# A change to a kernel

A Trainium2 kernel in raw Bass. Each change is traced through the code before it is run; then its result is given, and at the end why.

## The inputs

From the reference program:

~~~python
D_MODEL = 1024
BATCH = 1
SEQ = 128
DEPTH = 2
DEC_BATCH = 1
DEC_SEQ = 512
PAST_LEN = 128
GRID_W = 64
HEAD_DIM = 64
N_Q_HEADS = 8
N_KV_HEADS = 2
Q_PER_KV = N_Q_HEADS // N_KV_HEADS
ATTN_W = N_Q_HEADS * HEAD_DIM
KV_W = N_KV_HEADS * HEAD_DIM
WINDOW = 128
BLOCK = 128
ATTN_SCALE = 0.125
ROPE_THETA = 10000.0
NEG = -1e30
RWKV_HEADS = 4
RWKV_W = RWKV_HEADS * HEAD_DIM
DECAY_RANK = 64
ICLR_RANK = 64
GATE_RANK = 128
SHIFT_WIDTH = 3
DECAY_SCALE = 0.6065306597126334
GN_EPS = 64e-5
RWKV_IN_W = 3 * RWKV_W + GATE_RANK + 2 * DECAY_RANK + 2 * ICLR_RANK
RWKV_SPLITS = (RWKV_W, 2 * RWKV_W, 3 * RWKV_W, 3 * RWKV_W + GATE_RANK,
               3 * RWKV_W + GATE_RANK + 2 * DECAY_RANK)
FNET_GROUPS = 4
FNET_W = FNET_GROUPS * HEAD_DIM
MIX_W = ATTN_W + RWKV_W + FNET_W
IN_W = ATTN_W + 2 * KV_W + RWKV_IN_W + FNET_W
IN_SPLITS = (ATTN_W, ATTN_W + KV_W, ATTN_W + 2 * KV_W, ATTN_W + 2 * KV_W + RWKV_IN_W)
D_FF = -(-8 * D_MODEL // (3 * 256)) * 256
RMS_EPS = 1e-6
~~~

The reference program's inputs, by name, type and shape:

~~~text
x_prompt: float32 [1, 128, 1024]
x_sample: float32 [1, 512, 1024]
cache_k: float32 [1, 2, 128, 2, 64]
cache_v: float32 [1, 2, 128, 2, 64]
state_rwkv: float32 [1, 2, 2, 4, 64, 64]
c: float32 [1, 1024]
c_ctx: float32 [1024]
w_ada: float32 [2, 1024, 6144]
b_ada: float32 [2, 6144]
norm_mix_g: float32 [2, 1024]
norm_ffn_g: float32 [2, 1024]
w_in: float32 [2, 1024, 2176]
w_out: float32 [2, 1024, 1024]
attn_sink: float32 [2, 8]
rwkv_shift_w: float32 [2, 3, 1152]
rwkv_w0: float32 [2, 2, 256]
rwkv_w_up: float32 [2, 2, 64, 256]
rwkv_a0: float32 [2, 2, 256]
rwkv_a_up: float32 [2, 2, 64, 256]
rwkv_g_up: float32 [2, 128, 256]
rwkv_k_k: float32 [2, 256]
rwkv_k_a: float32 [2, 256]
rwkv_r_k: float32 [2, 4, 64]
rwkv_ln_g: float32 [2, 256]
rwkv_ln_b: float32 [2, 256]
ffn_w_in: float32 [2, 1024, 5632]
ffn_w_out: float32 [2, 2816, 1024]
norm_final_g: float32 [1024]
~~~

## The kernel

This version passes the check below. Parts that the changes do not touch are left out, as marked.

~~~python
import math
import numpy as np
import concourse.bass as bass
from concourse import mybir
from contextlib import ExitStack
D = 1024
NC_ = 128
NL = 512
T = NL + NC_
DEPTH = 2
KT = D // 128
DFF = 2816
# ... lines 13 to 56 left out
def ready_counts():
    tot, out = [0] * SLOTS, []
    for i, (_, kind, _) in enumerate(CHUNKS):
# ... lines 60 to 74 left out
UNITS = split_units()
# ... lines 76 to 180 left out
def build(nc, I, O):
# ... lines 182 to 188 left out
    with ctx:
# ... lines 190 to 207 left out
        mats = sb("mats", [128, 9, 128])
# ... lines 209 to 258 left out
        ident, swapm, onesD, ones64, mean64 = (mats[:, i, :] for i in range(5))
# ... lines 260 to 317 left out
        PS = ctx.enter_context(nc.psum_tensor("PS", [128, 8, 512], f32))
        ps = [PS[:, i, :] for i in range(8)]
# ... lines 320 to 342 left out
        mrow_sb = sig("mrow_sb", 12)
        mcol_ps = sig("mcol_ps", 12)
# ... lines 345 to 407 left out
        def unit_weights(l, u):
            _, ck, g, nk = UNITS[u]
# ... lines 410 to 424 left out
        def _(e):
            e.dma_start(crow[0:8, :], I["c"][0].rearrange("(a p) -> a p", p=128)).then_inc(ld_const, 16)
            e.dma_start(crow[8:16, :], I["c_ctx"].rearrange("(a p) -> a p", p=128)).then_inc(ld_const, 16)
            e.dma_start(mats[:, :, :], I["t_mats"]).then_inc(ld_const, 16)
# ... lines 429 to 523 left out
        def _(e):
# ... lines 525 to 573 left out
                                        I["state_rwkv"][0, l, d, 2 * t + g]).then_inc(ld_state[t](16), 16)
                def by_r_and_rate(t):
                    e.wait_ge(exps_ready.sem, exps_ready.upto(l, t + 1))
                    taken(e, l, ("kinv", t))
                    rb = ush[:, t:t + 1, :].to_broadcast([128, 2, T])
                    kb = rate[t].unsqueeze(1).to_broadcast([128, 2, T])
                    H, A_, R_, K_, B_ = row_of[t]
                    nc.gpsimd.tensor_tensor(H[:, R_:R_ + 2, :], H[:, R_:R_ + 2, :], rb, MUL)
                    nc.gpsimd.tensor_tensor(H[:, A_:A_ + 2, :], H[:, A_:A_ + 2, :], kb, MUL).then_inc(ar_done(), 1)
                state_in(0)
                by_r_and_rate(0)
                state_in(1)
                e.wait_ge(fin_sb.sem, fin_sb.upto(l, 1))
                for t in range(2):
                    for d in range(2):
                        for g in range(2):
                            e.dma_start(O["new_s"][0, l, d, 2 * t + g],
                                        stout[:, t, d, 64 * g:64 * g + 64]).then_inc(fin_st(16), 16)
                for u in range(NPROJ, FFN0):
                    weight_low(u)
                e.wait_ge(fin_st.sem, fin_st.upto(l, 128))
                e.wait_ge(kv_stored.sem, kv_stored.upto(l, 32))
                for u in range(FFN0, NUNIT):
                    weight_low(u)
        @block.tensor
        def _(e):
            mm = nc.tensor.matmul
            tr = nc.tensor.transpose
            e.wait_ge(ld_const, 16 * 3)
            tr(ps[6][:, 0:16], crow, ident[0:16, 0:16]).then_inc(xT_ps, 1)
            for t in range(5):
                e.wait_ge(ld_x[t], 16)
                for g in range(2):
                    n = 2 * t + g
                    if n >= 2:
                        e.wait_ge(xT_sb, n - 1)
                    for k in range(4):
                        last = tr(ps[4 + n % 2][:, 128 * k:128 * k + 128],
                                  xin[:, t, 512 * g + 128 * k:512 * g + 128 * k + 128], ident)
                    last.then_inc(xT_ps, 1)
            e.wait_ge(c_ready, 4)
            e.wait_ge(xT_sb, 10)
            def quarters(out, w, k, n, v):
                for c in range(4):
                    last = mm(out[32 * c:32 * c + 32, 0:QW], w, v[:, QW * c:QW * c + QW], start=(k == 0), stop=(k == n - 1))
                return last
            def spread(lat, cx, v):
                for at, n, c in ((0, QW, 0), (QW, QW, 1), (2 * QW, QW, 2), (3 * QW, NL - 3 * QW, 3), (NL, NC_, 3)):
                    w = mats[:, 5 + c, :]
                    out = cx[:, at - NL:at - NL + n] if at >= NL else lat[:, at:at + n]
                    last = mm(out, w, v[:, at - QW * c:at - QW * c + n], start=True, stop=True)
                return last
            for l in range(DEPTH):
                def begin(name):
                    i, lat, cx = acc_item(name)
                    e.wait_ge(acc_free[i % 2].sem, acc_free[i % 2].upto(l, i // 2))
                    return lat, cx
                def chunk(name, of=None):
                    n = CHUNK_AT[(l if of is None else of,) + name]
                    e.wait_ge(w_ready[n % SLOTS], READY[n])
                    return ring[:, n % SLOTS, :]
                def both(lat, cx, w, k, n, v):
                    mm(lat[:, :], w, v[:, 0:NL], start=(k == 0), stop=(k == n - 1))
                    return mm(cx[:, 0:NC_], w, v[:, NL:T], start=(k == 0), stop=(k == n - 1))
                def norm_part(la, which, k):
                    e.wait_ge(sq_ready.sem, sq_ready.upto(la, which * KT + k + 1))
                    done = sq_used if k < KT - 1 else nsum_ready
                    quarters(ps[5], onesD[:, 0:32], k, KT, sq[:, k % 2, :]).then_inc(
                        done(), 1)
                def last_part(k):
                    e.wait_ge(sq_ready.sem, sq_ready.upto(DEPTH, k + 1))
                    for at, c0, step in ((0, 0, 128), (128, NL, 0)):
                        for c in range(4):
                            last = mm(ps[5][32 * c:32 * c + 32, at:at + 128], onesD[:, 0:32],
                                      sq[:, k % 2, c0 + step * c:c0 + step * c + 128],
                                      start=(k == 0 and at == 0), stop=(k == KT - 1), skip_group_check=True)
                    last.then_inc((sq_used if k < KT - 1 else nsum_ready).sem, 1)
                    if k >= 1:
                        e.wait_ge(xo_sb, k)
                    for t in range(5):
# ... lines 654 to 659 stand in the diff
                    spread(lat, cx, rot[:, 0:QW]).then_inc(acc_ready(), 1)
                def ada_half(i, la):
                    if i >= 4 and i % 2 == 0:
                        e.wait_ge(mrow_sb.sem, mrow_sb.upto(la, i // 2 - 1))
                    bank = ps[6 + i // 2 % 2]
                    w = chunk(("ada", i), la)[:, 0:2048].rearrange("p (k c) -> p k c", k=KT)
                    at = 256 * (i % 2)
                    for k in range(KT):
                        c = 32 * (k % 4)
                        last = mm(bank[c:c + 32, at:at + 256], csil[:, k, :], w[:, k, :],
                                  start=(k < 4), stop=(k >= KT - 4))
                    last.then_inc(ada_done(), 1)
                def ada_rows(j):
                    ada_half(2 * j, l)
                    ada_half(2 * j + 1, l)
                def ada_cols(j, la):
                    e.wait_ge(mrow_sb.sem, mrow_sb.upto(la, j + 1))
                    bank = ps[4] if j < 4 else ps[5]
                    for g in range(4):
                        mt = 4 * j + g
                        last = mm(bank[:, 2 * mt:2 * mt + 2], mrow[:, 128 * g:128 * g + 128], pick[:, :],
                                  start=True, stop=True)
                    last.then_inc(mcol_ps(), 1)
                def unit(u, order, total, first=0):
                    name, ck, g, nk = UNITS[u]
                    if first == 0:
                        begin(name)
                        e.wait_ge(wl_ready.sem, wl_ready.upto(l, u + 1))
                    i, lat, cx = acc_item(name)
                    which = 0 if u < NPROJ else 1
                    hi, lo = ((in_hi, in_lo) if which == 0 else (h_hi, h_lo)) if nk == KT else (hid_hi, hid_lo)
                    if name[0] == "out":
                        hi, lo = row_hi, row_lo
                    w_hi, w_lo = unit_weights(l, u)[2:]
                    for n, (k, p) in enumerate(order, first):
                        if u in (0, FFN0) and p == 0:
                            e.wait_ge(h_ready.sem, h_ready.upto(l, which * KT + k + 1))
                        if u in (0, FFN0) and p == 2:
                            e.wait_ge(hl_ready.sem, hl_ready.upto(l, which * KT + k + 1))
                        if name[:2] == ("f2", 0) and p == 0:
                            e.wait_ge(hid_split.sem, hid_split.upto(l, FH * name[2] + k + 1))
                        if u == NPROJ and p == 0:
                            e.wait_ge(row_high.sem, row_high.upto(l, ROW_AT[k] + 1))
                        if u == NPROJ and p == 2:
                            e.wait_ge(row_low.sem, row_low.upto(l, ROW_AT[k] + 1))
                        w = (w_lo if p == 1 else w_hi)[:, k, :]
                        v = (lo[:, ROW_LO[k], :] if lo is row_lo else lo[:, k, :]) if p == 2 else (
                            hi[k] if hi is row_hi else hi[:, k, :])
                        mm(lat[:, 0:TH], w, v[:, 0:TH], start=(n == 0), stop=(n == total - 1))
                        last = mm(cx[:, 0:TH], w, v[:, TH:T], start=(n == 0), stop=(n == total - 1))
                    if first + len(order) == total:
                        last.then_inc(acc_ready(), 1)
                def first_two(u):
                    on_high = [(k, p) for k in range(KT) for p in (0, 1)]
                    on_low = [(k, 2) for k in range(KT)]
                    unit(u, on_high, 3 * KT)
                    unit(u + 1, on_high, 3 * KT)
                    unit(u, on_low, 3 * KT, len(on_high))
                    unit(u + 1, on_low, 3 * KT, len(on_high))
                def whole(u):
                    nk = UNITS[u][3]
                    unit(u, [(k, p) for k in range(nk) for p in range(3)], 3 * nk)
                if l == 0:
                    ada_rows(0)
                    ada_rows(1)
                    ada_cols(0, l)
                    for k in range(KT):
                        norm_part(0, 0, k)
                    ada_cols(1, l)
                e.wait_ge(ld_prow.sem, ld_prow.upto(l, ld_prow.per))
                lat, cx = begin(("small", 0))
                tr(lat[:, 0:NPR], prow[:, :], ident[0:NPR, 0:NPR]).then_inc(acc_ready(), 1)
                if l == 0:
                    ada_rows(2)
                    ada_rows(3)
                    ada_cols(2, l)
                    ada_cols(3, l)
                def swap(r):
# ... lines 738 to 744 stand in the diff
                    whole(UNIT_OF[("rw", m)])
                    if m % 2 == 0:
                        ada_cols(3 + m // 2, l)
                    if m % 2 == 1 or m == 8:
                        ada_rows(4 + m // 2)
                whole(UNIT_OF[("q", 0)])
                ada_cols(8, l)
                whole(UNIT_OF[("q", 1)])
                swap(0)
                ada_rows(9)
                whole(UNIT_OF[("q", 2)])
                ada_cols(9, l)
                swap(1)
                whole(UNIT_OF[("q", 3)])
                swap(2)
                ada_rows(10)
                whole(UNIT_OF[("k", 0)])
                ada_cols(10, l)
                swap(3)
                whole(UNIT_OF[("v", 0)])
                swap(4)
                ada_rows(11)
                whole(UNIT_OF[("fn", 0)])
                ada_cols(11, l)
                lat, cx = begin(("kvT", 0))
                taken(e, l, ("v", 0))
                for t in range(4):
                    tr(lat[:, 128 * t:128 * t + 128], KK[:, 128 * t:128 * t + 128], ident)
                tr(cx[:, 0:128], KK[:, NL:T], ident)
                tr(cx[:, 128:256], kt[:, NL:T], ident).then_inc(acc_ready(), 1)
                lat, cx = begin(("ckT", 0))
                e.wait_ge(ld_par.sem, ld_par.upto(l, ld_par.per))
                tr(lat[:, 0:128], ckv[:, 0, :], ident).then_inc(acc_ready(), 1)
                whole(UNIT_OF[("fn", 1)])
                def lora_rows(kind, t):
                    which, src = {"w": (0, 7), "a": (1, 8)}[kind]
                    for d in range(2):
                        lat, cx = begin((kind, t, d))
                        both(lat, cx, lora[64 * d:64 * d + 64, which, 128 * t:128 * t + 128], 0, 1,
                             ush[64 * d:64 * d + 64, src, :]).then_inc(acc_ready(), 1)
                def ft1(t):
                    lat, cx = begin(("ft1", t))
                    for f in range(2):
                        last = mm(lat[:, 256 * f:256 * f + 256], uf[:, f, 128 * t:128 * t + 128], tx_[:, 256:512],
                                  start=True, stop=True)
                    last.then_inc(acc_ready(), 1)
                def ft2(f):
                    lat, cx = begin(("ft2", f))
                    if f == 0:
                        taken(e, l, ("ft1", 3))
                        taken(e, l, ("ft1", 4))
                    for t in range(4):
                        mm(lat[:, :], Z[:, t, 256 * f:256 * f + 128], tc_[:, 512 * t:512 * t + 512],
                           start=(t == 0), stop=False)
                        mm(lat[:, :], Z[:, t, 256 * f + 128:256 * f + 256], ts_[:, 512 * t:512 * t + 512],
                           start=False, stop=(t == 3))
                    mm(cx[:, 0:128], Z[:, 4, 256 * f:256 * f + 128], tx_[:, 0:128], start=True, stop=False)
                    mm(cx[:, 0:128], Z[:, 4, 256 * f + 128:256 * f + 256], tx_[:, 128:256],
                       start=False, stop=True).then_inc(acc_ready(), 1)
                e.wait_ge(lora_in.sem, lora_in.upto(l, 1))
                lora_rows("w", 0)
                lora_rows("a", 0)
                taken(e, l, ("fn", 0))
                taken(e, l, ("fn", 1))
                tx_ = chunk(("dftx", 0))
                ft1(0)
                ft1(1)
                for t in range(2):
                    lat, cx = begin(("kk", t))
                    e.wait_ge(kk_sq.sem, kk_sq.upto(l, t + 1))
                    quarters(lat, ones64[:, 48:80], 0, 1, rate_sq[t]).then_inc(acc_ready(), 1)
                for t in range(2, 5):
                    ft1(t)
                for t in range(2):
                    lat, cx = begin(("bonus", t))
                    e.wait_ge(rk_prod.sem, rk_prod.upto(l, t + 1))
                    both(lat, cx, ones64, 0, 1, bon[t]).then_inc(acc_ready(), 1)
                for t in range(2):
                    lat, cx = begin(("kinv", t))
                    e.wait_ge(kk_inv.sem, kk_inv.upto(l, t + 1))
# ... lines 825 to 830 left out
                def attention(first, last_pair, items_before):
                    for q_ in range(2):
                        e.wait_ge(acc_free[q_].sem, acc_free[q_].upto(l, (items_before + 1 - q_) // 2))
                    def scores(m):
# ... lines 835 to 838 left out
                        for kind, t, nt in key_runs(b):
                            w = 128 * nt
                            for g in range(2):
                                r = slice(64 * g, 64 * g + 64)
                                src = kcT[r, :] if kind == "cache" else kt[r, 128 * t:128 * t + w]
                                last = mm(ps[2 * (m % 2) + g][:, at:at + w], qt[r, j, 128 * b:128 * b + 128], src,
# ... lines 845 to 847 left out
                    def transposes(m):
                        b, j = ATT[m]
                        for g in range(2):
# ... lines 851 to 854 left out
                            for c in range(len(key_tiles(b))):
                                last = tr(ps[4 + g][:, 128 * c:128 * c + 128], Pm[:, m % 3, g, 1 + 128 * c:129 + 128 * c],
                                          ident)
                            last.then_inc(pt_ps(), 1)
                    def values(m):
# ... lines 860 to 865 left out
                        for c, (kind, t) in enumerate(tiles):
                            for g in range(2):
                                v = (ckv[:, 1, 64 * g:64 * g + 64] if kind == "cache"
                                     else vtok[:, 128 * t + 64 * g:128 * t + 64 * g + 64])
                                mm(bank[64 * g:64 * g + 64, 0:128], v, PT[:, m % 4, c, g, :],
                                   start=(c == 0), stop=(c == len(tiles) - 1))
                        e.wait_ge(den_diag.sem, den_diag.upto(l, m + 1))
                        for g in range(2):
                            last = mm(bank[64 * g:64 * g + 64, 128:256], ones[:, :], dg[:, m % 2, g, :],
# ... lines 875 to 890 left out
                def state_in(ht):
                    e.wait_ge(ld_state[ht].sem, ld_state[ht].upto(l, 64))
                    for d in range(2):
                        tr(ps[7][:, 64 * d:64 * d + 64], s0in[0:64, d, :], ident[0:64, 0:64]).then_inc(s0_ps(), 1)
                def recurrence(first, last_group, items_before, pairs_before):
# ... lines 896 to 898 left out
                    def token_tiles(g, n):
# ... lines 900 to 907 left out
                        tr(b0[:, 256:384], H[:, A_ + d, c], ident)
                        tr(b0[:, 384:512], H[:, K_ + d, c], ident)
                        tr(b1[:, 256:384], H[:, B_ + d, c], ident)
                        tr(b1[:, 384:512], ush[:, 4 + ht, c], ident).then_inc(tok_ps(), 1)
                    tiled = 0
                    for g in range(first, last_group):
# ... lines 914 to 922 left out
                        if g == 3:
                            for ht in range(2):
                                for d in range(2):
                                    last = tr(ps[6][0:64, 256 * ht + 128 * d:256 * ht + 128 * d + 128],
                                              St[ht][:, d, 0, :], ident)
# ... lines 928 to 933 left out
                        for n, (p, ht, d, t) in enumerate(group):
# ... lines 935 to 938 left out
                            for hd, hs, ck, cs, c in tiles:
                                mm(ps[2 * p + hd][cs, 256:320], H[hs, A_ + d, c], H[hs, B_ + d, c],
                                   start=True, stop=True)
                            for hd, hs, ck, cs, c in tiles:
                                mm(ps[2 * p + hd][cs, 0:128], H[hs, K_ + d, c], H[hs, d:d + 3:2, c],
                                   start=True, stop=True)
                            for hd, hs, ck, cs, c in tiles:
                                last = mm(ps[2 * p + hd][cs, 128:256], H[hs, B_ + d, c], H[hs, d:d + 3:2, c],
# ... lines 947 to 949 left out
                        for n, (p, ht, d, t) in enumerate(group):
# ... lines 951 to 953 left out
                            for hd, ck, cs in halves:
                                mm(b1[cs, 64 * hd:64 * hd + 64], T0[p][cs, hd, :], eye64[cs, :],
                                   start=(hd == 0), stop=False, skip_group_check=True)
                            for hd, ck, cs in halves:
                                last = mm(b1[cs, 128 + 64 * hd:192 + 64 * hd], eye64[cs, :], T0[p][cs, hd, :],
# ... lines 959 to 961 left out
                        for lv in range(1, 6):
                            at = 5 * base + (lv - 1) * ng
                            for n, (p, ht, d, t) in enumerate(group):
                                e.wait_ge(xy_sb.sem, xy_sb.upto(l, gx + (lv - 1) * ng + n + 1))
                                for hd, ck, cs in halves:
                                    last = mm(ps[2 * p][cs, 64 * hd:64 * hd + 64], LP[p][cs, hd, BA, :],
                                              XY[p][cs, 2 + hd, :], start=True, stop=True)
                                last.then_inc(p1_ps(), 1)
                            for n, (p, ht, d, t) in enumerate(group):
                                e.wait_ge(p1_sb.sem, p1_sb.upto(l, at + n + 1))
                                b1 = ps[2 * p + 1]
                                for hd, ck, cs in halves:
                                    mm(b1[cs, 64 * hd:64 * hd + 64], P1[p][cs, hd, :], XY[p][cs, hd, :],
                                       start=False, stop=(lv == 5), skip_group_check=True)
                                for hd, ck, cs in halves:
                                    at_x = slice(128 + 64 * hd, 192 + 64 * hd)
                                    if lv < 5:
                                        last = mm(b1[cs, at_x], XY[p][cs, hd, :], P1[p][cs, hd, :],
                                                  start=False, stop=(lv == 4), skip_group_check=True)
                                    else:
                                        last = mm(b1[cs, at_x], LP[p][cs, hd, KA, :],
                                                  TOK[p][cs, tV, 64 * hd:64 * hd + 64], start=True, stop=True)
                                last.then_inc(xy_ps(), 1)
                        for n, (p, ht, d, t) in enumerate(group):
                            e.wait_ge(xy_sb.sem, xy_sb.upto(l, gx + 5 * ng + n + 1))
                            for hd, ck, cs in halves:
                                last = mm(ps[2 * p][cs, 128 * hd:128 * hd + 128], XY[p][cs, hd, :],
                                          a_and_w1(p, cs, hd), start=True, stop=True)
                            last.then_inc(ug_ps(), 1)
                        for n, (p, ht, d, t) in enumerate(group):
# ... lines 992 to 994 left out
                            for o, hd, b, r, ho in quads:
                                mm(b[o, 0:128], UG[p][r, hd, 0, :], b_and_br(p, r, hd), start=True, stop=True)
                            for o, hd, b, r, ho in quads:
                                mm(b[o, 128:192], TOK[p][r, tK, ho], TOK[p][r, tV, ho], start=True, stop=False)
                            for o, hd, b, r, ho in quads:
                                mm(b[o, 128:192], TOK[p][r, tB, ho], UG[p][r, hd, 1, :], start=False, stop=True)
                            for o, hd, b, r, ho in quads:
                                mm(b[o, 192:256], TOK[p][r, tV, ho], LP[p][r, hd, KR, :], start=True, stop=False,
                                   skip_group_check=True)
                            for o, hd, b, r, ho in quads:
                                last = mm(b[o, 192:256], UG[p][r, hd, 1, :], LP[p][r, hd, BR, :], start=False,
# ... lines 1006 to 1008 left out
                        order = y_order(group)
                        for i, (p, ht, d, t, hf, ck) in enumerate(chain_steps(group)):
                            n = [q[0] for q in group].index(p)
                            e.wait_ge(qmn_sb.sem, qmn_sb.upto(l, base + n + 1))
                            slot, need = PLAN[(ht, g, d, ck)]
                            if need is None and g == CTX_GROUP:
                                e.wait_ge(ctx_zero.sem, ctx_zero.upto(l, 1))
                            elif need is None:
                                e.wait_ge(s0_sb.sem, s0_sb.upto(l, 2 * ht + d + 1))
                            else:
                                e.wait_ge(st_sb.sem, st_sb.upto(l, need))
                            if needs_state(ck, d):
                                for o in rows_of:
                                    last = mm(ps[2 * p + 1 - hf][o, 256:320], MN[o, p, 0, hf, :], St[ht][o, d, slot, :],
                                              start=False, stop=True, skip_group_check=True)
                                last.then_inc(st_ps(), 1)
                                nchain[0] += 1
                            for o in rows_of:
                                last = mm(ps[2 * p + hf][o, 192:256], St[ht][o, d, slot, :], Qt[p][o, hf, :],
                                          start=False, stop=True, skip_group_check=True)
                            seen[p] = seen.get(p, 0) + 1
                            if seen[p] == 2:
                                last.then_inc(y_ps(), 1)
                            if g in (0, 3) and i in (4, 5):
                                n = i - 4
                                assert GROUPS[g + 1][n][0] == order[n][0]
                                e.wait_ge(y_sb.sem, y_sb.upto(l, base + n + 1))
                                token_tiles(g + 1, n)
                                tiled = n + 1
                    e.wait_ge(st_sb.sem, st_sb.upto(l, nchain[0]))
                    e.wait_ge(y_sb.sem, y_sb.upto(l, len(GROUPS[0]) * last_group))
                recurrence(0, CTX_GROUP, ITEM_AT[("out", 0)], NATT_A)
                attention(NATT_A, NATT, ITEM_AT[("out", 0)])
                recurrence(CTX_GROUP, len(GROUPS), ITEM_AT[("out", 0)], NATT)
                ahead = l + 1 if l + 1 < DEPTH else None
                def post_begin(name):
                    i, lat, cx = post_item(name)
                    if i >= 2:
                        e.wait_ge(post_free[i % 2].sem, post_free[i % 2].upto(l, i // 2))
                    return lat, cx
                early = [(k, p) for k in ROW_EARLY for p in range(3)]
                late = [(k, p) for k in ROW_LATE for p in range(3)]
                n0, n1 = 9, 6
                for t in range(2):
                    lat, cx = post_begin(("mean", t))
                    both(lat, cx, mean64, 0, 1, ush[:, 2 + t, :]).then_inc(post_ready(), 1)
                unit(NPROJ, early[:n0], 3 * KT)
                for t in range(2):
                    lat, cx = post_begin(("var", t))
                    e.wait_ge(ysq_ready.sem, ysq_ready.upto(l, t + 1))
                    quarters(lat, mean64[:, 48:80], 0, 1, e01[:, t, :]).then_inc(post_ready(), 1)
                unit(NPROJ, early[n0:], 3 * KT, n0)
                unit(NPROJ + 1, early[:n1], 3 * KT)
                for t in range(2):
                    lat, cx = post_begin(("vinv", t))
                    e.wait_ge(var_inv.sem, var_inv.upto(l, t + 1))
                    spread(lat, cx, e01[:, t, 0:QW]).then_inc(post_ready(), 1)
                unit(NPROJ + 1, early[n1:], 3 * KT, n1)
                for t in range(2):
                    lat, cx = post_begin(("g", t))
                    both(lat, cx, lora[:, 2, 128 * t:128 * t + 128], 0, 1, ush[:, 6, :]).then_inc(post_ready(), 1)
                post_taken(e, l, ("g", 0))
                post_taken(e, l, ("g", 1))
                if ahead:
                    ada_half(0, ahead)
                    ada_half(1, ahead)
                unit(NPROJ, late, 3 * KT, len(early))
                unit(NPROJ + 1, late, 3 * KT, len(early))
                for m in range(2, KT):
                    unit(NPROJ + m, early + late, 3 * KT)
                    norm_part(l, 1, m - 2)
                    if ahead and m == 3:
                        ada_cols(0, ahead)
                        ada_half(2, ahead)
                        ada_half(3, ahead)
                    if ahead and m == 5:
                        ada_cols(1, ahead)
                        ada_half(4, ahead)
                        ada_half(5, ahead)
                norm_part(l, 1, KT - 2)
# ... lines 1089 to 1098 stand in the diff
                for u in range(FFN0 + 2, NUNIT):
                    name = UNITS[u][0]
                    whole(u)
                    if name[0] == "f2" and name[2] == 1 and name[1] > 0:
                        if ahead:
                            norm_part(ahead, 0, name[1] - 1)
# ... lines 1105 to 1110 stand in the diff
            e.wait_ge(root_done.sem, root_done.upto(DEPTH, 1))
            mm(ps[5][:, 256:260], rot[:, 0:128], mats[:, 5:9, 0], start=True, stop=True)
            mm(ps[5][:, 260:261], rot[:, 128:256], mats[:, 5, 0:1], start=True, stop=True).then_inc(rcol_ps, 1)
        @block.scalar
        def _(e):
            act = nc.scalar.activation
            e.wait_ge(mn_zero, 5)
            e.wait_ge(xT_ps, 1)
            act(cvec[:, :], ps[6][:, 0:16], ACT.Copy).then_inc(c_ready, 1)
            e.wait_ge(c_ready, 1)
            act(csil_s[:, :], cvec[:, 0:16], ACT.Sigmoid).then_inc(c_ready, 1)
            for n in range(10):
                t, g = n // 2, n % 2
                e.wait_ge(xT_ps, n + 2)
                c = slice(128 * t, 128 * t + 128)
                act(x[:, 4 * g:4 * g + 4, c], ps[4 + n % 2][:, :].rearrange("p (k t) -> p k t", k=4),
                    ACT.Copy).then_inc(xT_sb, 1)
            def norm_square(l, which, k):
                if k >= 2:
                    e.wait_ge(sq_used.sem, sq_used.upto(l, which * (KT - 1) + k - 1))
                act(sq[:, k % 2, :], x[:, k, :], ACT.Square).then_inc(sq_ready() if l < DEPTH else sq_ready.sem, 1)
            def load_root_table():
                act(root_table[:, :], eps[:, 0:1], ACT.Sqrt)
            def norm_root(l, which):
                e.wait_ge(nsum_ready.sem, nsum_ready.upto(l, which + 1))
                act(rot[:, 0:QW], ps[5][:, 0:QW], ACT.Sqrt, bias=eps[:, 0:1]).then_inc(
                    root_done(), 1)
            def norm_shift(l, which):
                dst = h_hi if which else in_hi
                for k in range(KT):
                    e.wait_ge(h_scaled.sem, h_scaled.upto(l, which * KT + k + 1))
                    for s, (a, b) in enumerate(STREAMS):
                        last = act(dst[:, k, a:b], h[:, k, a:b], ACT.Identity,
                                   bias=mod[:, 24 * which + k, s:s + 1])
                    last.then_inc(h_ready(), 1)
            e.wait_ge(xT_sb, 10)
            for l in range(DEPTH):
                def ready(name):
                    i, lat, cx = acc_item(name)
                    e.wait_ge(acc_ready.sem, acc_ready.upto(l, i + 1))
                    return acc_free[i % 2], lat, cx
                layer_before(e, l)
                if l == 0:
                    for k in range(KT):
                        norm_square(0, 0, k)
                norm_root(l, 0)
                free, lat, cx = ready(("small", 0))
                act(par[:, :], lat[:, 0:NPR], ACT.Copy).then_inc(free(), 1)
                taken(e, l, ("small", 0))
                act(omka[:, :], par[:, PR_KA:PR_KA + 2], ACT.Copy, scale=-1.0, bias=1.0).then_inc(par_ready(), 1)
                def weight_high(u, of=None):
                    if u >= 2:
                        e.wait_ge(acc_ready.sem, acc_ready.upto(l, ITEM_AT[UNITS[u - 2][0]] + 1))
                    n, raw_w, hi, lo = unit_weights(l if of is None else of, u)
                    e.wait_ge(w_ready[n % SLOTS], READY[n])
                    act(hi, raw_w, ACT.Copy).then_inc(wh_ready(), 1)
                if l == 0:
                    weight_high(0)
                    weight_high(1)
                norm_shift(l, 0)
                e.wait_ge(pads_zero.sem, pads_zero.upto(l, 1))
                def ada_rows(j, la):
                    e.wait_ge(ada_done.sem, ada_done.upto(la, 2 * j + 2))
                    e.wait_ge(mcol_ps.sem, mcol_ps.upto(la, j))
                    act(mrow[:, :], ps[6 + j % 2][:, :], ACT.Copy).then_inc(mrow_sb(), 1)
                for m in range(9):
                    weight_high(m + 2)
                    free, lat, cx = ready(("rw", m))
                    if m >= 2:
                        e.wait_ge(conv_out.sem, conv_out.upto(l, m - 1))
                    act(raw[:, m % 2, 1:TH + 1], lat[:, 0:TH], ACT.Copy)
                    act(raw[:, m % 2, TH + 1:NL + 1], cx[:, 0:NL - TH], ACT.Copy)
                    act(raw[:, m % 2, NL + 2:T + 2], cx[:, NL - TH:TH], ACT.Copy)
                    w1 = par[:, PR_SHIFT + 9 + m:PR_SHIFT + 10 + m]
                    act(ush[:, m, 0:TH], lat[:, 0:TH], ACT.Copy, scale=w1)
                    act(ush[:, m, TH:T], cx[:, 0:TH], ACT.Copy, scale=w1).then_inc(free(), 1)
                    if m % 2 == 1 or m == 8:
                        ada_rows(4 + m // 2, l)
                for r, name in enumerate((("q", 0), ("q", 1), ("q", 2), ("q", 3), ("k", 0))):
                    weight_high(UNIT_OF[name] + 2)
# ... lines 1191 to 1404 left out
        def _(e):
# ... lines 1406 to 1412 left out
            V.tensor_reduce(pick[:, :], ident.rearrange("p (j s) -> p s j", j=4)[:, 0:2, :], AX.X, ADD).then_inc(c_ready, 1)
            V.tensor_tensor(csil[:, :, 0:2].rearrange("p k s -> p s k"), cvec[:, 0:16].rearrange("p (s k) -> p s k", s=2),
                            csil_s.rearrange("p (s k) -> p s k", s=2), MUL).then_inc(c_ready, 1)
            V.tensor_tensor(eye64[:, :], ident[:, 0:64], ident[:, 64:128], ADD)
# ... lines 1417 to 1445 left out
            for l in range(DEPTH):
# ... lines 1447 to 1566 left out
                def attention(first, last_pair, between):
# ... lines 1568 to 1579 left out
                    def inverse(m):
# ... lines 1581 to 1585 left out
                        V.tensor_tensor(dg[:, m % 2, :, :], ident.unsqueeze(1).to_broadcast([128, 2, 128]),
# ... lines 1587 to 1780 left out
def tables():
    out = {}
    p = np.arange(128)
    mats = np.zeros((128, 9, 128), np.float32)
    mats[p, 0, p] = 1.0
    mats[p, 1, p ^ 16] = 1.0
    mats[:, 2, :] = 1.0 / D
    same_head = (p[:, None] // HD) == (p[None, :] // HD)
    mats[:, 3, :] = same_head
    mats[:, 4, :] = same_head / float(HD)
    for c in range(4):
        mats[32 * c, 5 + c, 0:HD] = 1.0
        mats[32 * c + 16, 5 + c, HD:128] = 1.0
    out["t_mats"] = mats
# ... lines 1795 to 1834 left out
def kernel(**inputs):
# ... lines 1836 to 1839 left out
    arrays, I, O = {}, {}, {}
# ... lines 1841 to 1843 left out
        I[name] = nc.dram_tensor("in_" + name, a.shape, f32, kind="ExternalInput").ap()
# ... lines 1845 to 1848 left out
    return tuple(r.results[0]["out_" + name] for name, _ in OUTS)
~~~

## The check

Each version is built for the chip and then run in the instruction-level simulator with its race detector on. The run must end, and the outputs must be finite and agree with the reference within bounds. A version can fail by a data race, a semaphore race, a deadlock, NaN or inf, wrong values, a read of memory that it has not written, or a refusal by the build. The simulator fills memory that was never written with NaN and refuses most reads of bytes that still belong to an earlier tile.

## Change 1, to the kernel above

~~~diff
--- before.py
+++ after.py
@@ -654,6 +654,9 @@
                         out = ps[4 + 2 * (k % 2)][:, 128 * t:128 * t + 128] if t < 4 else ps[7][:, 0:128]
                         last = tr(out, x[:, k, 128 * t:128 * t + 128], ident)
                     last.then_inc(xo_ps, 1)
+                def warm(n):
+                    for _ in range(n):
+                        mm(ps[6][:, 0:256], ident, mats[:, 0:2, :], start=True, stop=True)
                 def inverse(which):
                     lat, cx = begin(("inv", which))
                     e.wait_ge(rms_inv.sem, rms_inv.upto(l, which + 1))
@@ -738,7 +741,9 @@
                     lat, cx = begin(("swap", r))
                     e.wait_ge(rot_raw.sem, rot_raw.upto(l, r + 1))
                     mm(lat[:, :], swapm, raw[:, r % 2, 0:NL], start=True, stop=True).then_inc(acc_ready(), 1)
+                warm(4)
                 inverse(0)
+                warm(4)
                 first_two(0)
                 ada_rows(4)
                 for m in range(2, 9):
@@ -1089,10 +1094,15 @@
                 if ahead:
                     ada_cols(2, ahead)
                     ada_half(6, ahead)
+                else:
+                    warm(4)
                 norm_part(l, 1, KT - 1)
                 if ahead:
                     ada_half(7, ahead)
+                else:
+                    warm(3)
                 inverse(1)
+                warm(4)
                 first_two(FFN0)
                 if ahead:
                     ada_cols(3, ahead)
@@ -1105,6 +1115,7 @@
                         else:
                             last_part(name[1] - 1)
                 if ahead:
+                    warm(4)
                     norm_part(ahead, 0, KT - 1)
                 else:
                     last_part(KT - 1)
~~~

### Trace

1. Hunks in order.
 - Hunk 1 defines `warm(n)`: n matmuls into `ps[6][:, 0:256]`, stationary `ident`, moving `mats[:, 0:2, :]`, start and stop both set, no wait and no increment.
 - Hunk 2 puts `warm(4)` before and after `inverse(0)`, in both layers.
 - Hunk 3 adds `warm(4)` and `warm(3)` in the `else` branches around `norm_part(l, 1, KT - 1)` (layer 1 only), and `warm(4)` after `inverse(1)` in both layers.
 - Hunk 4 adds `warm(4)` before `norm_part(ahead, 0, KT - 1)`, layer 0 only.

2. Are the operands legal and written? `ident` is [128,128]; `mats[:, 0:2, :]` is [128,2,128], 256 moving columns; the output is 256 fp32, 1 KiB of a 2 KiB bank. A split moving operand against a flat output already appears as `H[hs, d:d+3:2, c]` into `[cs, 0:128]`. `mats` arrives by DMA, and the queue opens with `e.wait_ge(ld_const, 16 * 3)`, the full count of the three loads. This closes.

3. Who uses bank 6? `ada_half` picks `ps[6 + i // 2 % 2]`, so even j lands in bank 6 and odd j in bank 7. Among the other printed users are the `crow` transpose, the state transposes at `g == 3`, and odd k in `last_part` (`ps[4 + 2 * (k % 2)]`). Norm sums are in bank 5 and `ada_cols` in 4 or 5. The `acc_item` and `post_item` bodies are left out. The `acc_free` waits before attention writes `ps[2 * (m % 2) + g]` point to banks 0 to 3 for acc items.

4. Layer 0, before `inverse(0)`: can the copy of row j=2 still be reading bank 6? `ada_rows(2)` fills bank 6 and `ada_rows(3)` bank 7. Then `ada_cols(3, l)` runs `e.wait_ge(mrow_sb.sem, mrow_sb.upto(la, j + 1))`, count 4, which follows the copy of j=2, count 3. The bank is idle. The initial `crow` read ended before `e.wait_ge(c_ready, 4)`.
 After `inverse(0)` and `first_two(0)`, `ada_rows(4)` writes bank 6 with `start=(k < 4)`; the Trainium skill's TensorE page says matmuls complete in program order, so the dummy result is overwritten, not added.

5. Layer 0 tail, ahead = 1. `ada_half(4)` and `(5)` fill bank 6 at m=5. `ada_cols(2, ahead)` waits for three row copies, so j=2 has been read. `ada_half(6)` and `(7)` use bank 7. The `warm(4)` after `inverse(1)` therefore meets an idle bank 6, and so does hunk 4's, since no `ada_half` into bank 6 intervenes. In layer 1 the two calls around `inverse(0)` also precede the next bank 6 writer, `ada_rows(4)`.

6. Layer 1, the `else` calls: no `ada_cols` wait guards them. Could a post item, attention or state read of bank 6 be open? Before this point come `post_taken(e, l, ("g", 0))` and `("g", 1)`, unconditional. Post items are released two deep by `post_free[i % 2]`, so the last two cover the earlier ones. In layer 0, `ada_half(0, ahead)` writes bank 6 columns 0:256 directly after these same two waits, with only a weight-chunk wait added. Its i is 0, so no `mrow_sb` wait helps it. The layer 1 calls stand later still, after the `NPROJ` units. The row copies j=10 were closed by `ada_cols(10)`. The exact state-read lines are left out; the printed ordering supports an idle bank.

7. `last_part` writes bank 6 at odd k, and `xo_sb` marks its reads. Does a warm call follow it? It runs inside the last layer's FFN loop and in the final `else`; hunk 4 sits in the `if ahead` arm. All layer 1 warm calls precede that loop. No collision follows.

8. Could `start=True` break an open group? The PSUM page says it clears bits over the bank's written quadrants. Bank 6 has no partial group at any call: each `ada_half` stops at `stop=(k >= KT - 4)` before returning, and norm groups held open across the calls, `norm_part` k=6 to 7, live in bank 5. Those sums are untouched.

9. Waits: no semaphore count changes, and the dummy matmuls wait on nothing, so no cycle can arise. The dummy values are ident copies, finite, and nothing reads them before a fresh start.

10. Forecast: no fault found. The riskiest access is the layer 1 `else: warm(4)` into bank 6, closed by the two `post_taken` waits on the `g` items. The remaining doubt is the left-out post and state reads.

Verdict before the run: it passes the check (chance of passing: 93 in 100).

### Result

The version passed the check.

## Why change 1 passed

A near version failed with a data race:

~~~text
PsumBankConflict: PSUM bank conflict (core 0): PE WRITE(PS) and the earlier Activation READ(PS) both use PSUM bank 7, partitions 0-31, and nothing orders them: the earlier instruction is Activation instruction #460 and engine PE is only synchronized with Activation instructions through #458.
Prior Instruction I-18926 : ACT Activation wait:S[mcol_ps]>=15 out=[dt.float32@mrow_set:[[512, 128], [1, 512]]] in=[dt.float32@PS_set+3584:[[4096, 128], [1, 512]], 0, 1, 0] func=ActivationFunctionType.Copy  update:S[mrow_sb]++1
[cut]
~~~

From that version to this one:

~~~diff
--- before.py
+++ after.py
@@ -657,5 +657,5 @@
                 def warm(n):
                     for _ in range(n):
-                        mm(ps[7][:, 0:256], ident, mats[:, 0:2, :], start=True, stop=True)
+                        mm(ps[6][:, 0:256], ident, mats[:, 0:2, :], start=True, stop=True)
                 def inverse(which):
                     lat, cx = begin(("inv", which))
~~~

The delicate call is `warm(4)` after `inverse(1)` in layer 0, with `ahead` = 1. Before it, `ada_half(6, ahead)` and `ada_half(7, ahead)` fill row 3 through `bank = ps[6 + i // 2 % 2]`, which is bank 7. ScalarE copies that row out with `act(mrow[:, :], ps[6 + j % 2][:, :], ACT.Copy)`. TensorE passes no wait that covers that copy before `first_two(FFN0)`; its first wait on the copy's own `mrow_sb` count is in `ada_cols(3, ahead)`, which follows `first_two(FFN0)`.

`ps[6][:, 0:256]` avoids that open read. Bank 6 last held row 2, and `ada_cols(2, ahead)` already ran `e.wait_ge(mrow_sb.sem, mrow_sb.upto(la, j + 1))` for three copies of that layer.

The near version differs only in `ps[7]`. Its message blames a ScalarE copy waiting `S[mcol_ps]>=15`: with `sig("mcol_ps", 12)`, 12 + 3, so row 3 of layer 1's modulation, still unordered with the PE write. The message names that copy and an unnamed PE write; that the write is this call's is likely, because the other later calls follow `ada_cols(3, ahead)`.

The rule comes from the message and from the Trainium skill's PSUM page: two engines on one bank and 32-partition quadrant need ordering. The simulator pass proves nothing about the chip.

The trace in hindsight. The forecast was right. Step 5 decided it: `ada_cols(2, ahead)` waits for three copies, so row 2 has left bank 6, while `ada_half(6)` and `ada_half(7)`, the two halves of row 3, go to bank 7.

Step 9 is false in "The dummy values are ident copies": `mats[:, 0:2, :]` gives the identity in columns 0 to 127 and `mats[:, 1, :]`, the swap matrix, in columns 128 to 255. The values stay finite and the verdict is unchanged.

Steps 3 and 6 rested on left-out lines: the bodies of `acc_item` and `post_item`, and the reads of the `g == 3` state transposes. The result shows no conflict there in the simulator. Step 10 named the layer 1 `else: warm(4)` as riskiest; the near version's run points to the call after `inverse(1)` in layer 0.

To carry over. When dummy matmuls without waits are added into a PSUM bank, find, at each call, the last reader of that bank on another engine and the wait already passed on the TensorE queue that covers that read.
